# A change to a kernel

A Trainium2 kernel in raw Bass. Each change is traced through the code before it is run; then its result is given, and at the end why.

## The inputs

From the reference program:

~~~python
D_MODEL = 1024
BATCH = 1
SEQ = 256
DEPTH = 2
CHUNK = 64
Q_BLOCK = 128
RMS_EPS = 1e-6
ROPE_THETA = 10000.0
NEG_INF = -1e30
A_HEADS = 16
A_KV_HEADS = 2
A_GROUP = A_HEADS // A_KV_HEADS
A_HEAD_DIM = 64
A_WINDOW = 128
A_WIN_CHUNKS = A_WINDOW // CHUNK
B_HEADS = 8
B_Q_LORA = 384
B_KV_LORA = 256
B_NOPE = 64
B_ROPE = 32
B_V = 64
B_QK = B_NOPE + B_ROPE
D_FF = 4 * D_MODEL
IN_SPLITS = (A_HEADS * A_HEAD_DIM, A_KV_HEADS * A_HEAD_DIM, A_KV_HEADS * A_HEAD_DIM,
             B_Q_LORA, B_KV_LORA + B_ROPE, D_MODEL, D_MODEL)
IN_COLS = sum(IN_SPLITS)
IN_OFFSETS = tuple(int(v) for v in np.cumsum(IN_SPLITS)[:-1])
kernel_name = "hybrid_swa_sink_mla_gated_encoder"
_drawn_inputs = setup_inputs
def setup_inputs(seed: int = 0) -> dict:
    key = jax.random.key(seed)
    ks = jax.random.split(key, 24)
    def w(k, shape, fan_in):
        return jax.random.normal(k, shape, jnp.float32) * fan_in ** -0.5
    def gain(k, n):
        return 1.0 + 0.05 * jax.random.normal(k, (DEPTH, n), jnp.float32)
    x = jax.random.normal(ks[0], (BATCH, SEQ, D_MODEL), jnp.float32)
    positions = jnp.broadcast_to(jnp.arange(SEQ, dtype=jnp.int32)[None, :], (BATCH, SEQ))
    return {
        "x": x,
        "positions": positions,
        "g_mix_pre": gain(ks[1], D_MODEL),
        "g_mix_post": gain(ks[2], D_MODEL),
        "g_mlp_pre": gain(ks[3], D_MODEL),
        "g_mlp_post": gain(ks[4], D_MODEL),
        "w_in": w(ks[5], (DEPTH, D_MODEL, IN_COLS), D_MODEL),
        "b_gate": 0.1 * jax.random.normal(ks[6], (DEPTH, 2, D_MODEL), jnp.float32),
        "sinks": 0.5 * jax.random.normal(ks[7], (DEPTH, A_HEADS), jnp.float32),
        "q_norm": gain(ks[8], B_Q_LORA),
        "kv_norm": gain(ks[9], B_KV_LORA),
        "w_uq": w(ks[10], (DEPTH, B_Q_LORA, B_HEADS * B_QK), B_Q_LORA),
        "w_ukv": w(ks[11], (DEPTH, B_KV_LORA, B_HEADS * (B_NOPE + B_V)), B_KV_LORA),
        "w_oa": w(ks[12], (DEPTH, A_HEADS * A_HEAD_DIM, D_MODEL), A_HEADS * A_HEAD_DIM),
        "w_ob": w(ks[13], (DEPTH, B_HEADS * B_V, D_MODEL), B_HEADS * B_V),
        "w_out": w(ks[14], (DEPTH, D_MODEL, D_MODEL), D_MODEL),
        "w_mlp_in": w(ks[15], (DEPTH, D_MODEL, D_FF), D_MODEL),
        "w_mlp_out": w(ks[16], (DEPTH, D_FF, D_MODEL), D_FF),
    }
def setup_inputs(seed=0):
    import zlib
    import numpy as np
    out = dict(_drawn_inputs(seed))
    spreads = {}
    factors = {'sinks': 8.0}
    for name, (base, spread) in spreads.items():
        noise = np.random.default_rng([zlib.crc32(name.encode()), seed]).standard_normal(out[name].shape)
        drawn = base * np.exp(spread * noise) if base else spread * noise
        out[name] = __import__('jax').numpy.asarray(drawn.astype(out[name].dtype))
    for name, factor in factors.items():
        out[name] = (out[name] * factor).astype(out[name].dtype)
    return out
~~~

## The kernel

This version passes the check below. Parts that the changes do not touch are left out, as marked.

~~~python
from contextlib import ExitStack
import concourse.bass as bass
import numpy as np
from concourse import mybir
F32 = mybir.dt.float32
F32R = mybir.dt.float32r
I32 = mybir.dt.int32
BF16 = mybir.dt.bfloat16
ALU = mybir.AluOpType
ACT = mybir.ActivationFunctionType
AX = mybir.AxisListType.X
P = 128
D = 1024
SEQ = 256
DEPTH = 2
CHUNK = 64
TT = SEQ // P
KD = D // P
EPS = 1e-6
THETA = 10000.0
NEG = -1e30
AH, AKV, AD = 16, 2, 64
AG = AH // AKV
BH, BQL, BKL, BN, BR, BV = 8, 384, 256, 64, 32, 64
BQK = BN + BR
# ... lines 26 to 31 stand in the diff
SCALE_A = AD ** -0.5
SCALE_B = BQK ** -0.5
NCHUNK = SEQ // CHUNK
BK = BQK + NCHUNK
NPAIR = AG // 2
NGAIN = KD + KD + KQ + KV
# ... lines 38 to 44 stand in the diff
NL = len(LOADS)
NP = 2 * NL
RAW = 4
RING = 4
MJ = DFF // COL
L_MLP = 32
L_LOOP = L_MLP + 6
# ... lines 52 to 59 stand in the diff
    return (0, cut) if p % 2 == 0 else (cut, nk)
QUANTA = ([("A", 1, 0, 0, NPAIR), ("A", 0, 0, 0, 8), ("A", 1, 1, NPAIR, NPAIR)]
          + [("A", c, g, NPAIR * g, NPAIR) for g in range(AKV) for c in (2, 3)]
          + [("B", 0, 0, h, 4) for h in (0, 4)] + [("B", 1, 0, h, 2) for h in (0, 2, 4, 6)])
NQ = len(QUANTA)
NA = sum(q[0] == "A" for q in QUANTA)
CONST_STEPS = 10
NROUND = 10
P_STEP = 28
# ... lines 69 to 72 left out
def fill_order():
    out = [("x", t, h) for t in range(TT) for h in range(2)]
    out += [("cq", 0), ("cq", 1), ("angles",), ("ckv",), ("kA",), ("kpe",), ("qpe",)]
# ... lines 76 to 81 left out
FILLS = fill_order()
NF = len(FILLS)
FILL = {name: i for i, name in enumerate(FILLS)}
HI_KINDS = ("x", "cq", "ckv", "mix", "xm", "h")
HI_FILL = {name: i for i, name in enumerate(f for f in FILLS if f[0] in HI_KINDS)}
# ... lines 87 to 93 stand in the diff
SUM_PARTS = [(n, h) for n in SUMS for h in range(2 if n[0] in ("mixpost", "mlppost") else 1)]
NPART = len(SUM_PARTS)
WIDTH = {"x": D, "cq": BQL, "ckv": BKL, "mixpost": D, "xm": D, "mlppost": D}
class Pos:
    def __init__(self, l, j=None):
        self.l, self.j = l, j
    def count(self, per_layer, n, per_j=0):
        value = self.l * per_layer + n
        return value if self.j is None else value + self.j * per_j
class Steps:
    def __init__(self, eng, sem, per_layer=0, per_j=0):
        self.eng, self.sem, self.per_layer, self.per_j, self.n, self.pos = eng, sem, per_layer, per_j, 0, None
# ... lines 106 to 109 left out
def build(nc, x_d, pos_d, g_mix_pre, g_mix_post, g_mlp_pre, g_mlp_post, w_in, b_gate, sinks_d, q_norm,
          kv_norm, w_uq, w_ukv, w_oa, w_ob, w_out, w_mlp_in, w_mlp_out, out_d):
    ctx = ExitStack()
    with ctx:
        def sb(name, shape, dt=F32):
            return ctx.enter_context(nc.sbuf_tensor(name, shape, dt))
        def sem(name):
            return ctx.enter_context(nc.semaphore(name))
        raw = sb("raw", [P, RAW, 4 * COL])
        w_hi = sb("w_hi", [P, RING, 2 * COL], F32R)
        w_lo = sb("w_lo", [P, RING, 2 * COL], F32R)
        s1_both = sb("s1_both", [P, 2, KD, SEQ], F32R)
# ... lines 122 to 131 left out
        latent = sb("latent", [P, TT, BQL + BKL + BR])
        k_a = tok[:, 1, COL:D].rearrange("p (t g c) -> p t g c", t=TT, g=AKV)
# ... lines 134 to 139 left out
        qT_b = sb("qT_b", [BK, BH, SEQ])
# ... lines 141 to 159 left out
        gain_rows, gain_rest = post_g[0:DEPTH * KD, 0, 0:P], post_g[0:DEPTH * (NGAIN - KD), 1, 0:P]
# ... lines 161 to 170 left out
        acc = [ctx.enter_context(nc.psum_tensor(f"acc{i}", [P, COL], F32)) for i in range(4)]
        sc = [ctx.enter_context(nc.psum_tensor(f"sc{i}", [P, COL], F32)) for i in range(2)]
        tp = [ctx.enter_context(nc.psum_tensor(f"tp{i}", [P, COL], F32)) for i in range(2)]
        raw_full = [sem(f"raw_full{i}") for i in range(RAW)]
# ... lines 175 to 181 left out
        x_loaded = [sem(f"x_loaded{t}") for t in range(TT)]
        x_ready = [sem(f"x_ready{t}") for t in range(TT)]
        sums_ready = sem("sums_ready")
        rstd_ready = sem("rstd_ready")
        latent_out = sem("latent_out")
        proj_out = sem("proj_out")
        q_multiplied = sem("q_multiplied")
        angle_rows = sem("angle_rows")
        pool_roped = sem("pool_roped")
# ... lines 191 to 212 left out
        first_loaded = sem("first_loaded")
# ... lines 214 to 216 left out
        rest_loaded = sem("rest_loaded")
# ... lines 218 to 237 left out
        def raw_view(p):
            n, N = p // 2, LOADS[p // 2][2]
            k0, k1 = piece_rows(p)
# ... lines 241 to 247 left out
        def split_view(buf, p):
            k0, k1 = piece_rows(p)
# ... lines 250 to 274 left out
        h_banks = sc + tp
        def q_col(i):
            kind, t, g, h, n = QUANTA[i]
            return t * AKV * NPAIR + h if kind == "A" else TT * AH + t * BH + h
# ... lines 279 to 289 left out
            steps.link(eng.tensor_tensor(tmp, q[:, :, ::-1, :], sn, ALU.mult))
            steps.link(eng.tensor_tensor(q, q, cs, ALU.mult))
            return eng.tensor_tensor(q, q, tmp, ALU.add)
        block = ctx.enter_context(nc.Block())
        @block.sync
# ... lines 295 to 304 stand in the diff
            def load(pos, n, src, wait=True):
                _, nk, N = LOADS[n]
                if wait:
                    raw_free(pos, n)
                sp.dma_start(raw[:, n % RAW, 0:nk * N].rearrange("p (k n) -> p k n", k=nk),
                             src.rearrange("(k p) n -> p k n", p=P)).then_inc(raw_full[n % RAW], 16)
            for l in range(DEPTH):
# ... lines 312 to 318 stand in the diff
                            raw_free(pos, n)
                            for k in range(KQ):
                                sp.dma_start(raw[:, n % RAW, k * BH * (d1 - d0):(k + 1) * BH * (d1 - d0)]
                                             .rearrange("p (h d) -> p h d", h=BH),
                                             heads[:, k, :, d0:d1]).then_inc(raw_full[n % RAW], 16)
                            n += 1
                    for h in range(2):
# ... lines 326 to 339 stand in the diff
                    n += 1
                sp.dma_start(bias_g[:, :], b_gate[l].rearrange("a d -> (a d)").partition_broadcast(P))\
                    .then_inc(bias_loaded, 16)
                for c in range(4):
                    if c == 3:
                        for i, src in enumerate((g_mix_post, g_mlp_post)):
                            sp.dma_start(post_g[:, i, :], src[l].partition_broadcast(P)).then_inc(post_loaded, 16)
                    for h in range(2):
                        load(pos, n, w[h * COL:(h + 1) * COL, C_GATE + c * COL:C_GATE + (c + 1) * COL])
                        n += 1
                for src, h, c in ((w_oa, 0, 0), (w_oa, 1, 0), (w_oa, 0, 1), (w_ob, 0, 0), (w_oa, 1, 1), (w_ob, 0, 1),
                                  (w_out, 0, 0), (w_out, 0, 1), (w_out, 1, 0), (w_out, 1, 1)):
                    load(pos, n, src[l][h * COL:(h + 1) * COL, c * COL:(c + 1) * COL])
                    n += 1
                assert n == L_MLP
                def mlp_in(pos, n, j):
                    for h in range(2):
                        load(pos, n + h, w_mlp_in[l][h * COL:(h + 1) * COL, bass.ts(j, COL)])
                def mlp_out(pos, n, j):
                    for c in range(2):
                        load(pos, n + c, w_mlp_out[l][bass.ts(j, COL), c * COL:(c + 1) * COL])
# ... lines 361 to 363 left out
                with sp.Fori(0, LOOP_J) as j:
# ... lines 365 to 372 left out
            for t in range(TT):
                for c in range(2):
                    sp.wait_ge(x_ready[t], 4 * DEPTH + c + 1)
                    cols = slice(c * COL, (c + 1) * COL)
                    sp.dma_start(out_d[0, t * P:(t + 1) * P, cols], x[:, t, cols]).then_inc(stored[2 * t + c], 16)
            for done in stored:
                sp.wait_ge(done, 16)
        @block.gpsimd
        def _(pool):
# ... lines 382 to 402 left out
            def to_rstd(pos, name):
                c = SUMS[name]
                v = var[:, c:c + 1]
                pool.wait_ge(sums_ready, pos.count(NPART, SUM_PARTS.index((name, 0)) + 1))
                steps.link(g.tensor_tensor(v, sums[:, 0, c:c + 1], norm_k[:, 0], ALU.add))
                if (name, 1) in SUM_PARTS:
                    pool.wait_ge(sums_ready, pos.count(NPART, SUM_PARTS.index((name, 1)) + 1))
                    steps.link(g.tensor_tensor(v, v, sums[:, 1, c:c + 1], ALU.add))
                g.tensor_tensor(rstd[:, c:c + 1], v, norm_k[:, 1], ALU.pow).then_inc(rstd_ready, 1)
            def pool_rope(q, heads, half, t, stride):
                return rope(g, steps, gate_a[:, 1, 0:COL], q, heads, half, t, stride)
# ... lines 414 to 447 left out
            for l in range(DEPTH):
# ... lines 449 to 452 left out
                    to_rstd(pos, ("x", t))
                if l == 0:
                    pool.wait_ge(rstd_ready, TT)
                    chunk_rows(qT_b[BQK:BK, :, :], 0, 0, 1.0, 0.0)
                    chunk_rows(kT_b[BQK:BK, :, :], 1 - NCHUNK, 0, 0.0, NEG)
# ... lines 458 to 464 stand in the diff
                        c = SUMS[(name, t)]
# ... lines 466 to 473 stand in the diff
                    scale = rstd[:, SUMS[("x", t)]:SUMS[("x", t)] + 1].unsqueeze(2).to_broadcast([P, 4, AD // 2])
                    for a, table in enumerate((cost[:, t, :], sint[:, t, 1, :])):
                        ins = g.tensor_tensor(scaled_cs[:, a, t], table.unsqueeze(1).to_broadcast([P, 4, AD // 2]), scale,
# ... lines 477 to 493 stand in the diff
                    pool_rope(qb, BH, BR // 2, t, 2).then_inc(pool_roped, 1)
                    pool.wait_ge(pool_roped, pos.count(6, 2 * POOL_ROPED["qB"] + t + 1))
                pool.wait_ge(bank_done(("kpe",)), bank_turn(pos, ("kpe",)))
                g.tensor_copy(kT_b[BN:BQK, 1:BH, :], kT_b[BN:BQK, 0:1, :].to_broadcast([BR, BH - 1, SEQ]))\
# ... lines 498 to 507 left out
                pool.wait_ge(rstd_ready, pos.count(NSUM, c + 2))
# ... lines 509 to 520 left out
        def _(act):
# ... lines 522 to 530 left out
                s.activation(turns[:, :, :], ang[:, :, :], ACT.Sin, scale=0.5).then_inc(sines, 1)
                act.wait_ge(sines, 2)
                s.activation(neg_m[:, 0:1], turns[:, 0, 0:1], ACT.Exp)
            def hi(pos, upto):
                while state[0] <= upto:
                    p = state[0]
                    n = p // 2
                    if pos.l == 0 and pos.j is None and p == 0:
                        act.wait_ge(first_loaded, 16)
                    elif p % 2 == 0 or p == 1:
                        loads, in_layer = transfers(n)
                        act.wait_ge(raw_full[n % RAW], pos.count(16 * in_layer, 16 * loads, 16))
                    act.wait_ge(piece_used, pos.count(NP, p + 1, 8))
                    src, high = in_order(p, raw_view(p), split_view(w_hi, p))
                    s.copy(high, src).then_inc(hi_ready, 1)
                    state[0] += 1
            def turned_hi(pos, name):
                act.wait_ge(tp_full, pos.count(NF, FILL[name] + 1))
                b, kind = bank(name), name[0]
                if kind == "ckv":
                    for t in range(TT):
                        for k in range(KV):
                            i = 2 * t + k
                            ins = s.activation(s2_hi[:, KQ + k, t * P:(t + 1) * P], b[:, i * P:(i + 1) * P], ACT.Copy,
# ... lines 555 to 557 left out
                h, _, k0, nk, t = stationary(name)
                dst = h[:, k0:k0 + nk, t * P:(t + 1) * P]
                src = b[:, 0:nk * P].rearrange("p (k n) -> p k n", k=nk)
                col = {"x": G_PRE + k0, "xm": G_MLP + k0, "cq": G_QN}.get(kind)
                if col is None:
                    s.activation(dst, src, ACT.Copy, scale=0.5 if kind == "mix" else 1.0).then_inc(tp_hi, 1)
                    return
                for k in range(nk):
                    ins = s.activation(dst[:, k, :], src[:, k, :], ACT.Copy, scale=gain[:, col + k:col + k + 1])
# ... lines 567 to 583 left out
            def nope_copy(dst, h0, src):
                for odd in range(2):
                    ins = s.copy(dst[0:BN, h0 + odd:h0 + 4:2, :],
                                 src[odd * BN:(odd + 1) * BN, :].rearrange("p (h n) -> p h n", h=2))
                ins.then_inc(proj_out, 1)
            def y_high(pos, yi):
                act.wait_ge(pv_done, pos.count(NQ, YLAST[yi] + 1))
                h, _, k0, nk, t = stationary(("y", yi))
                s.copy(h[:, k0:k0 + nk, t * P:(t + 1) * P], acc[2 + yi % 2][:, :].rearrange("p (k n) -> p k n", k=nk))\
                    .then_inc(y_hi, 1)
            def sum_squares(name, part, src):
                c = SUMS[name]
                scale = rstd2_mean[:, name[1]:name[1] + 1] if name[0] == "mlppost" else WIDTH[name[0]] ** -0.5
                return s.activation(squares[:, name[1], part * COL:part * COL + src.free_size()], src, ACT.Square,
                                    scale=scale, accum_out=sums[:, part, c:c + 1])
            def sum_x(pos, name, at):
                act.wait_ge(x_loaded[name[1]], 16)
                act.wait_ge(x_ready[name[1]], pos.count(4, at))
                sum_squares(name, 0, x[:, name[1], :]).then_inc(sums_ready, 1)
            def rs(name):
                c = SUMS[name]
                return rstd[:, c:c + 1]
            def wait_rstd(pos, name):
                act.wait_ge(rstd_ready, pos.count(NSUM, SUMS[name] + 1))
            def used(pos, p, per_j=8):
                act.wait_ge(piece_used, pos.count(NP, RING + p + 1, per_j))
            def post_sums(pos, name, p, between=None):
                t = name[1]
                for c in range(2):
# ... lines 613 to 616 left out
                    sum_squares(name, c, acc[2 * c + t][:, :]).then_inc(sums_ready, 1)
# ... lines 618 to 629 left out
            def h_hi_of(pos, j, k0, p):
                if p is not None:
                    used(pos, p)
                for b in range(2):
                    act.wait_ge(h_ready, pos.count(TT * MJ, TT * j + b + 1, TT))
                    s.copy(s2_hi[:, k0 + 2 * b:k0 + 2 * b + 2, :], bank_of_h(tok, b)).then_inc(h_hi, 1)
            def exps(pos, i):
# ... lines 637 to 642 left out
                for a in range(n):
                    ins = s.activation(probs[:, i % 2, a * w:(a + 1) * w], sc[i % 2][:, a * w:(a + 1) * w],
# ... lines 645 to 648 left out
            for l in range(DEPTH):
                pos = Pos(l)
                if l == 0:
                    act.wait_ge(gains_now, 1)
                    turned_hi(pos, ("x", 0, 0))
                    hi(pos, 1)
                turned_hi(pos, ("x", 0, 1))
                hi(pos, 3)
# ... lines 657 to 659 left out
                    sum_x(pos, ("x", t), 2)
                hi(pos, 6)
                for t in range(TT):
                    act.wait_ge(latent_out, pos.count(2 * TT, t + 1))
                    sum_squares(("cq", t), 0, latent[:, t, 0:BQL]).then_inc(sums_ready, 1)
# ... lines 665 to 678 stand in the diff
                        s.activation(v_ends[early, 1], v[late], ACT.Copy, scale=rs(("x", t))[late])
                        for half, rows in enumerate((early, late)):
# ... lines 681 to 691 stand in the diff
                hi(pos, 20)
                used(pos, 17)
                for t in range(TT):
                    s.copy(gate_b[:, t, 0:BH * BR], sc[0][:, t * BH * BR:(t + 1) * BH * BR]).then_inc(proj_out, 1)
# ... lines 696 to 702 stand in the diff
                hi(pos, 25)
                turned_copy(pos, ("qpe",))
                hi(pos, 26)
                for c, p in ((0, 25), (1, 27)):
                    hi(pos, p + 3 - c)
                    used(pos, p)
                    nope_copy(kT_b, 4 * c, acc[2 * c])
                    for t in range(TT):
                        ins = s.copy(v_b[:, t, 4 * c * BV:4 * (c + 1) * BV], acc[2 * c + 1][:, t * 4 * BV:(t + 1) * 4 * BV])
                    ins.then_inc(proj_out, 1)
                for r in range(NROUND):
                    for i in (2 * r - 1, 2 * r):
# ... lines 715 to 720 left out
                        if i % 2 == 1:
# ... lines 722 to 724 left out
                            hi(pos, P_STEP + 3 + 2 * r)
# ... lines 726 to 794 left out
        def _(dve):
            v = nc.vector
            steps = Steps(dve, vec_step)
            dve.sem_inc(lo_ready, 2 * RAW)
            for done in tp_done:
                dve.sem_inc(done, 1)
# ... lines 801 to 805 left out
            v.tensor_copy(gain[:, 0:KD], gain_all[:, 0, 0:KD]).then_inc(gains_now, 1)
            made = Steps(dve, angle_step)
            def take_rest():
                dve.wait_ge(rest_turned, 1)
                for c, n in GAINS[1:]:
                    ins = v.tensor_copy(gain_all[:, 0:DEPTH, c:c + n],
                                        sc[1][:, DEPTH * (c - KD):DEPTH * (c - KD + n)]
                                        .rearrange("p (l k) -> p l k", l=DEPTH))
                made.link(ins)
                v.tensor_copy(gain[:, KD:NGAIN], gain_all[:, 0, KD:NGAIN]).then_inc(rest_now, 1)
# ... lines 816 to 834 left out
            def lo(pos, upto):
                while state[0] <= upto:
                    p = state[0]
                    dve.wait_ge(hi_ready, pos.count(NP, p + 1, 8))
                    src, high, low = in_order(p, raw_view(p), split_view(w_hi, p).bitcast(F32), split_view(w_lo, p))
                    v.tensor_tensor(low, src, high, ALU.subtract).then_inc(lo_ready, 1)
                    state[0] += 1
            def turned_lo(pos, name):
# ... lines 843 to 854 left out
                h, low, k0, nk, t = stationary(name)
                dst = low[:, k0:k0 + nk, t * P:(t + 1) * P]
                hiv = h[:, k0:k0 + nk, t * P:(t + 1) * P].bitcast(F32)
                src = b[:, 0:nk * P].rearrange("p (k n) -> p k n", k=nk)
# ... lines 859 to 862 left out
                elif col is None:
                    v.tensor_tensor(dst, src, hiv, ALU.subtract).then_inc(bank_done(name), 1)
                else:
                    for k in range(nk):
                        ins = v.scalar_tensor_tensor(out=dst[:, k, :], in0=src[:, k, :],
# ... lines 868 to 870 left out
            def h_lo_of(pos, j, k0):
                for b in range(2):
                    dve.wait_ge(h_hi, pos.count(TT * (MJ - 1), TT * (j - 1) + b + 1, TT))
                    kk = slice(k0 + 2 * b, k0 + 2 * b + 2)
# ... lines 875 to 884 left out
                    ins.then_inc(h_summed, 1)
            def turned_copy(pos, name):
                dve.wait_ge(tp_full, pos.count(NF, FILL[name] + 1))
                i = name[1]
                if i >= 2:
# ... lines 890 to 896 stand in the diff
                        to = slice((a + odd) % 2 * AD, ((a + odd) % 2 + 1) * AD)
                        table = turned_cs[rows, a].rearrange("p (c q) -> p c q", c=NCHUNK).unsqueeze(1)\
                            .to_broadcast([AD, 2, NCHUNK, CHUNK])
                        ins = v.tensor_tensor(qT_a[to, c, :, odd, u].rearrange("p c (x q) -> p x c q", x=2), src[rows], table,
                                              ALU.mult)
                ins.then_inc(q_multiplied, 1)
# ... lines 903 to 912 left out
            def y_low(pos, yi):
                dve.wait_ge(y_hi, pos.count(NY, yi + 1))
                h, low, k0, nk, t = stationary(("y", yi))
                v.tensor_tensor(low[:, k0:k0 + nk, t * P:(t + 1) * P], acc[2 + yi % 2][:, :].rearrange("p (k n) -> p k n", k=nk),
                                h[:, k0:k0 + nk, t * P:(t + 1) * P].bitcast(F32), ALU.subtract).then_inc(y_out, 1)
            def used(pos, p):
                dve.wait_ge(piece_used, pos.count(NP, RING + p + 1))
            def rs(name):
                c = SUMS[name]
                return rstd[:, c:c + 1]
            def wait_rstd(pos, name):
                dve.wait_ge(rstd_ready, pos.count(NSUM, SUMS[name] + 1))
# ... lines 925 to 937 left out
            def gate_logits(pos, c):
                used(pos, P_STEP + 4 * c + 3)
                if c == 0:
                    dve.wait_ge(pool_roped, pos.count(6, 6))
# ... lines 942 to 959 left out
            def update_x(pos, name, which, between=None, before=None):
                t = name[1]
                for c in range(2):
                    if c == 1 and before is not None:
                        before()
                    dve.wait_ge(sums_ready, pos.count(NPART, SUM_PARTS.index((name, c)) + 1))
                    src, dst, gain_row = acc[2 * c + t][:, :], probs[:, c, :], post_g[:, which, c * COL:(c + 1) * COL]
                    if name[0] == "mlppost":
                        ins = v.scalar_tensor_tensor(out=dst, in0=src, scalar=rstd2[:, t:t + 1], in1=gain_row,
                                                     op0=ALU.mult, op1=ALU.mult)
                    else:
                        ins = v.tensor_tensor(dst, src, gain_row, ALU.mult)
# ... lines 972 to 975 left out
                for c in range(2):
                    cols = slice(c * COL, (c + 1) * COL)
                    v.scalar_tensor_tensor(out=x[:, t, cols], in0=probs[:, c, :], scalar=rs(name), in1=x[:, t, cols],
# ... lines 979 to 982 left out
            for l in range(DEPTH):
# ... lines 984 to 986 left out
                if l == 0:
                    dve.wait_ge(gains_now, 1)
                    take_angles()
                    lo(pos, 1)
                    turned(pos, ("x", 0, 0))
                    turned(pos, ("x", 0, 1))
# ... lines 993 to 1006 stand in the diff
                lo(pos, 14)
                turned(pos, ("cq", 0))
                turned(pos, ("cq", 1))
                lo(pos, 18)
                dve.wait_ge(sinks_loaded, pos.count(16, 16))
                for x_ in range(2):
                    rows = slice(x_ * CHUNK, (x_ + 1) * CHUNK)
                    v.tensor_scalar(neg_sink[rows, :].rearrange("p (u o) -> p u o", o=2),
                                    sink_in[rows, :].rearrange("p (u x o) -> p u x o", x=2, o=2)[:, :, x_], -1.0, None, ALU.mult)
                turned(pos, ("ckv",))
                lo(pos, 20)
# ... lines 1018 to 1020 left out
                lo(pos, 22)
                multiply_q(pos, 0, 1)
                lo(pos, 26)
                used(pos, 23)
                multiply_q(pos, 1, 0)
                lo(pos, 28)
                multiply_q(pos, 1, 1)
                lo(pos, 30)
# ... lines 1029 to 1109 left out
        def _(pe):
# ... lines 1111 to 1115 left out
            nc.tensor.transpose(sc[0][:, 0:n], gain_rows[:, :], ident[0:n, 0:n]).then_inc(gains_turned, 1)
# ... lines 1117 to 1119 left out
            def turn_rest():
                pe.wait_ge(rest_loaded, 16 * (len(GAINS) - 1))
                n = DEPTH * (NGAIN - KD)
                nc.tensor.transpose(sc[1][:, 0:n], gain_rest[:, :], ident[0:n, 0:n]).then_inc(rest_turned, 1)
            def turn(pos, name, blocks):
                b = bank(name)
                pe.wait_ge(bank_done(name), pos.count(NF // 2, FILL[name] // 2 + 1))
                for i, src in reversed(list(enumerate(blocks))):
                    rows = src.free_size()
                    ins = nc.tensor.transpose(b[0:rows, i * P:(i + 1) * P], src, ident[:, :])
                ins.then_inc(tp_full, 1)
            def turned(pos, name):
                pe.wait_ge(bank_done(name), bank_turn(pos, name))
            def product(pos, p, k0, stat, banks, start=False, stop=False, tiles=(0, 1), release=True, mark=None,
                        free=None, between=None):
                a, b = piece_rows(p)
                N = LOADS[p // 2][2]
                h, low = stat
                pe.wait_ge(lo_ready, pos.count(NP, 2 * RAW + p + 1, 8))
                wh = split_view(w_hi, p).rearrange("p (k n) -> p k n", k=b - a)
                wl = split_view(w_lo, p).rearrange("p (k n) -> p k n", k=b - a)
                for t in tiles:
                    if free is not None:
                        free(t)
                    tk = slice(t * P, (t + 1) * P)
                    for k in range(b - a):
                        kk = k0 + a + k
                        if k == 0 and between is not None:
                            between()
                        mm(banks[t][:, 0:N], h[:, kk, tk], wh[:, k, :], start=(start and k == 0), stop=False)
                        mm(banks[t][:, 0:N], h[:, kk, tk], wl[:, k, :], start=False, stop=False)
                        ins = mm(banks[t][:, 0:N], low[:, kk, tk], wh[:, k, :], start=False,
                                 stop=(stop and k == b - a - 1))
                if release:
                    ins.then_inc(piece_used, 1)
                elif mark is not None:
                    ins.then_inc(mark, 1)
            s1, s2, yb = (s1_hi, s1_lo), (s2_hi, s2_lo), (yb_hi, yb_lo)
            def turn_x(pos, kind, t, halves=(0, 1)):
                for h in halves:
                    pe.wait_ge(x_half if t == 0 and h == 0 else x_loaded[t], 16)
                    pe.wait_ge(x_ready[t], pos.count(4, (2 if kind == "xm" else 0) + h + 1))
                    turn(pos, (kind, t, h), [x[:, t, (4 * h + k) * P:(4 * h + k + 1) * P] for k in range(4)])
            def first_product(pos, p0, kind, turned0=False):
                N = LOADS[p0 // 2][2]
                def part(t, xs, ws, pieces, first=False, last=False, release=False):
                    for i in pieces:
                        w = split_view(ws, p0 + i).rearrange("p (k n) -> p k n", k=2)
                        if ws is w_lo:
                            pe.wait_ge(lo_ready, pos.count(NP, 2 * RAW + p0 + i + 1))
# ... lines 1170 to 1200 left out
            def turned_product(pos, p, banks, free=None, between=None):
                for i in range(4):
                    if i == 2 and between is not None:
                        between()
                    pe.wait_ge(lo_ready, pos.count(NP, 2 * RAW + p + i + 1, 8))
                    wh, wl = (split_view(w, p + i).rearrange("p (k n) -> p k n", k=2) for w in (w_hi, w_lo))
                    for f in range(4):
                        if i == 0 and f % 2 == 0 and free is not None:
                            free(f // 2)
                        out, cols = banks[f // 2][:, (f % 2) * SEQ:(f % 2 + 1) * SEQ], slice(f * P, (f + 1) * P)
                        for k in range(2):
                            kk = 2 * i + k
                            mm(out, wh[:, k, cols], s1_hi[:, kk, :], start=(i == 0 and k == 0 and f % 2 == 0), stop=False)
                            mm(out, wh[:, k, cols], s1_lo[:, kk, :], start=False, stop=False)
                            ins = mm(out, wl[:, k, cols], s1_hi[:, kk, :], start=False, stop=(i == 3 and k == 1 and f % 2 == 1))
                    ins.then_inc(piece_used, 1)
            def turned_piece(pos, p, stat, k0, banks, block, first, last, free=None, release=True):
                h, low = stat
                a, b = piece_rows(p)
                pe.wait_ge(lo_ready, pos.count(NP, 2 * RAW + p + 1))
                wh, wl = (split_view(w, p).rearrange("p (k n) -> p k n", k=b - a) for w in (w_hi, w_lo))
                for f in range(2 * len(banks)):
                    if first and f % 2 == 0 and free is not None:
                        free(f // 2)
                    out = banks[f // 2][:, (f % 2) * SEQ:(f % 2 + 1) * SEQ]
                    for k in range(b - a):
                        kk = k0 + a + k
                        mm(out, block(wh, k, f), h[:, kk, :], start=(first and k == 0 and f % 2 == 0), stop=False)
                        mm(out, block(wh, k, f), low[:, kk, :], start=False, stop=False)
                        ins = mm(out, block(wl, k, f), h[:, kk, :], start=False, stop=(last and k == b - a - 1 and f % 2 == 1))
                if release:
                    ins.then_inc(piece_used, 1)
            def token_piece(pos, p, stat, k0, bank, cols, first, last):
                h, low = stat
                a, b = piece_rows(p)
                pe.wait_ge(lo_ready, pos.count(NP, 2 * RAW + p + 1))
# ... lines 1237 to 1274 left out
            def values_a(pos, i):
# ... lines 1276 to 1286 left out
                else:
                    pt = probsT[:, i % 2, :].rearrange("p (a e x q) -> p e a x q", a=2, e=2, x=2)
                    for odd in range(2):
                        rows = slice(odd * AD, (odd + 1) * AD)
                        ins = mm(outs[g][rows], v_ends[:, c - 1, g, :], pt[:, odd], start=True, stop=True)
                ins.then_inc(pv_done, 1)
            def values(pos, i):
# ... lines 1294 to 1300 left out
                y = acc[2 + yi % 2]
                for pair in range(n // 2):
                    cols = slice((h // 2 + pair) * P, (h // 2 + pair + 1) * P)
                    for b in range(w // P):
                        for odd in range(2):
                            a = 2 * pair + odd
# ... lines 1307 to 1310 left out
            def projected(pos, name):
                return lambda t: pe.wait_ge(proj_out, pos.count(10, 2 * PROJ[name] + t + 1))
            def gate_free(pos, name):
                return lambda t: pe.wait_ge(gated_out, pos.count(16, 2 * GATED[name] + t + 1))
            pair = [acc[0:2], acc[2:4]]
# ... lines 1316 to 1352 stand in the diff
                                     first, last, free=free, release=False)
                        if first:
                            free(1)
                        token_piece(pos, p, s2, KQ, pair[c][1], lambda w, k: w[:, k, 4 * BN:COL], first, last)
                turned(pos, ("kA",))
                pe.wait_ge(consts_ready, CONST_STEPS)
                for r in range(NROUND):
                    for i in (2 * r - 1, 2 * r):
                        if i < 2:
                            pe.wait_ge(q_multiplied, pos.count(4, 3 if r == 0 else 4))
# ... lines 1363 to 1369 left out
                    for i in (2 * r, 2 * r + 1):
                        p, free = P_STEP + i, None
                        if i % 4 == 0 and i < 16:
                            free = projected(pos, "ukv0") if i == 0 else gate_free(pos, f"g{i // 4 - 1}")
                        if i < 16:
                            product(pos, p, 4 * (i % 4 // 2), s1, pair[0], i % 4 == 0, i % 4 == 3, free=free)
                        else:
                            product(pos, p, 4 * (i % 4 // 2), s2, sc, i % 4 == 0, i % 4 == 3)
# ... lines 1378 to 1411 left out
                def mlp_in_wide(pos, p):
                    for i in range(4):
                        pe.wait_ge(lo_ready, pos.count(NP, 2 * RAW + p + i + 1, 8))
# ... lines 1415 to 1466 left out
~~~

## The check

Each version is built for the chip and then run in the instruction-level simulator with its race detector on. The run must end, and the outputs must be finite and agree with the reference within bounds. A version can fail by a data race, a semaphore race, a deadlock, NaN or inf, wrong values, a read of memory that it has not written, or a refusal by the build. The simulator fills memory that was never written with NaN and refuses most reads of bytes that still belong to an earlier tile.

## Change 1, to the kernel above

~~~diff
--- before.py
+++ after.py
@@ -26,6 +26,7 @@
 DFF = 4 * D
 COL = 512
 KQ, KV = BQL // P, BKL // P
+L_PE, L_CKV = BQL, BQL + BR
 C_Q, C_KV, C_CQ = 0, AH * AD, AH * AD + 2 * AKV * AD
 C_CKV = C_CQ + BQL
 C_GATE = C_CKV + BKL + BR
@@ -38,7 +39,7 @@
 G_PRE, G_MLP, G_QN, G_KVN = 0, KD, 2 * KD, 2 * KD + KQ
 GAINS = ((G_PRE, KD), (G_MLP, KD), (G_QN, KQ), (G_KVN, KV))
 LOADS = (
-    [("cq", 4, BQL)] * 2 + [("ckv", 4, BKL + BR)] * 2 + [("kv", 4, 2 * AKV * AD)] * 2
+    [("cqpe", 4, BQL + BR)] * 2 + [("kvc", 2, 2 * AKV * AD + BKL)] * 4
     + [("q", 4, COL)] * 2 + [("uqp", KQ, BH * BR)] + [("uqn", KQ, COL)] + [("q", 4, COL)] * 2 + [("ukv", KV, COL)] * 2
     + [("gate", 4, COL)] * 8 + [("oa", 4, COL)] * 3 + [("ob", 4, COL)] + [("oa", 4, COL)] + [("ob", 4, COL)]
     + [("out", 4, COL)] * 4 + [("mlp", 4, COL)] * 32)
@@ -52,8 +53,9 @@
 LOOP_J = MJ - 3
 assert NL == 64 and LOADS[L_MLP][0] == "mlp" and LOADS[L_MLP - 1][0] == "out"
 def transfers(n):
-    upto = sum(KQ if LOADS[m][0] in ("uqp", "uqn") else 1 for m in range(n % RAW, n + 1, RAW))
-    return upto, sum(KQ if LOADS[m][0] in ("uqp", "uqn") else 1 for m in range(n % RAW, NL, RAW))
+    def parts(m):
+        return {"uqp": KQ, "uqn": KQ, "cqpe": 2, "kvc": 2}.get(LOADS[m][0], 1)
+    return sum(parts(m) for m in range(n % RAW, n + 1, RAW)), sum(parts(m) for m in range(n % RAW, NL, RAW))
 def piece_rows(p):
     nk = LOADS[p // 2][1]
     cut = (nk + 1) // 2
@@ -87,7 +89,7 @@
 NHI = len(HI_FILL)
 assert NF % 2 == 0
 PROJ = {n: i for i, n in enumerate(("kv", "uqp", "uqn", "ukv0", "ukv1"))}
-POOL_ROPED = {n: i for i, n in enumerate(("kA", "kpe", "qB"))}
+POOL_ROPED = {n: i for i, n in enumerate(("kpe", "kA", "qB"))}
 GATED = {n: i for i, n in enumerate(("g0", "g1", "g2", "g3", "oa0", "ob0", "oa1", "ob1"))}
 SUMS = {n: i for i, n in enumerate((s, t) for s in ("x", "cq", "ckv", "mixpost", "xm", "mlppost") for t in range(TT))}
 NSUM = len(SUMS)
@@ -295,10 +297,16 @@
         def _(sp):
             sp.dma_start(gain_rows[:, :], g_mix_pre.rearrange("l (k p) -> (l k) p", p=P)).then_inc(gains_loaded, 16)
             sp.dma_start(x[:, 0, 0:COL], x_d[0, 0:P, 0:COL]).then_inc(x_half, 16)
+            def load_columns(n, l, row0, k0, k1, done, ranges):
+                width, at = LOADS[n][2], 0
+                for c0, N in ranges:
+                    sp.dma_start(raw[:, n % RAW, k0 * width:k1 * width].rearrange("p (k n) -> p k n", k=k1 - k0)[:, :, at:at + N],
+                                 w_in[l][row0 + k0 * P:row0 + k1 * P, c0:c0 + N].rearrange("(k p) n -> p k n", p=P))\
+                        .then_inc(done, 16)
+                    at += N
+            cq_pe = ((C_CQ, BQL), (C_CKV + BKL, BR))
             for k0, k1 in (piece_rows(0), piece_rows(1)):
-                sp.dma_start(raw[:, 0, k0 * BQL:k1 * BQL].rearrange("p (k n) -> p k n", k=k1 - k0),
-                             w_in[0][k0 * P:k1 * P, C_CQ:C_CQ + BQL].rearrange("(k p) n -> p k n", p=P))\
-                    .then_inc(first_loaded if k0 == 0 else raw_full[0], 16)
+                load_columns(0, 0, 0, k0, k1, first_loaded if k0 == 0 else raw_full[0], cq_pe)
             sp.dma_start(x[:, 0, COL:D], x_d[0, 0:P, COL:D]).then_inc(x_loaded[0], 16)
             def raw_free(pos, n):
                 sp.wait_ge(lo_ready, pos.count(NP, 2 * n + 2, 8))
@@ -312,7 +320,22 @@
                 pos = Pos(l)
                 w = w_in[l]
                 n = 0
-                for c0, N in ((C_CQ, BQL), (C_CKV, BKL + BR), (C_KV, 2 * AKV * AD), (0, COL), (COL, COL)):
+                for h in range(2):
+                    if l > 0 or h > 0:
+                        raw_free(pos, n)
+                        load_columns(n, l, h * COL, 0, 4, raw_full[n % RAW], cq_pe)
+                    if l == 0 and h == 1:
+                        sp.dma_start(x[:, 1, :], x_d[0, P:2 * P, :]).then_inc(x_loaded[1], 16)
+                    n += 1
+                for q in range(4):
+                    raw_free(pos, n)
+                    load_columns(n, l, 2 * q * P, 0, 2, raw_full[n % RAW], ((C_KV, 2 * AKV * AD), (C_CKV, BKL)))
+                    if l == 0 and q == 1:
+                        for src, (c, k) in list(zip((g_mix_pre, g_mlp_pre, q_norm, kv_norm), GAINS))[1:]:
+                            sp.dma_start(gain_rest[DEPTH * (c - KD):DEPTH * (c - KD + k), :],
+                                         src.rearrange("l (k p) -> (l k) p", p=P)).then_inc(rest_loaded, 16)
+                    n += 1
+                for c0, N in ((0, COL), (COL, COL)):
                     if n == 8:
                         heads = w_uq[l].rearrange("(k p) (h d) -> p k h d", p=P, h=BH)
                         for d0, d1 in ((BN, BQK), (0, BN)):
@@ -326,14 +349,7 @@
                         if n == 6:
                             raw_free(pos, n)
                             sp.dma_start(sink_in[:, :], sinks_d[l].partition_broadcast(P)).then_inc(sinks_loaded, 16)
-                        if l > 0 or n > 0:
-                            load(pos, n, w[h * COL:(h + 1) * COL, c0:c0 + N], wait=n != 6)
-                        if l == 0 and n == 1:
-                            sp.dma_start(x[:, 1, :], x_d[0, P:2 * P, :]).then_inc(x_loaded[1], 16)
-                        if l == 0 and n == 3:
-                            for src, (c, k) in list(zip((g_mix_pre, g_mlp_pre, q_norm, kv_norm), GAINS))[1:]:
-                                sp.dma_start(gain_rest[DEPTH * (c - KD):DEPTH * (c - KD + k), :],
-                                             src.rearrange("l (k p) -> (l k) p", p=P)).then_inc(rest_loaded, 16)
+                        load(pos, n, w[h * COL:(h + 1) * COL, c0:c0 + N], wait=n != 6)
                         n += 1
                 for c in range(2):
                     load(pos, n, w_ukv[l][:, c * COL:(c + 1) * COL])
@@ -458,7 +474,7 @@
                     for half in range(2):
                         consts.link(g.memset(v_first[half * CHUNK:(half + 1) * CHUNK, :, (1 - half) * AD:(2 - half) * AD], 0.0))
                     assert consts.n == CONST_STEPS
-                for name, c0, N in (("cq", 0, BQL), ("ckv", BQL, BKL)):
+                def scale_latents(name, c0, N):
                     for t in range(TT):
                         to_rstd(pos, (name, t))
                     for t in range(TT):
@@ -466,8 +482,9 @@
                         pool.wait_ge(rstd_ready, pos.count(NSUM, c + 1))
                         rows = latent[:, t, c0:c0 + N]
                         g.tensor_tensor(rows, rows, rstd[:, c:c + 1].to_broadcast([P, N]), ALU.mult).then_inc(latent_scaled, 1)
+                scale_latents("cq", 0, BQL)
                 if l == 0:
-                    pool.wait_ge(rstd_ready, 3 * TT)
+                    pool.wait_ge(rstd_ready, 2 * TT)
                     tables()
                 pool.wait_ge(rstd_ready, pos.count(NSUM, TT))
                 for t in range(TT):
@@ -477,17 +494,18 @@
                                               ALU.mult)
                 ins.then_inc(angle_rows, 1)
                 for t in range(TT):
+                    pool.wait_ge(latent_out, pos.count(2 * TT, t + 1))
+                    kp = latent[:, t, L_PE:L_PE + BR]
+                    pool_rope(kp.rearrange("p (h c d) -> p h c d", h=1, c=2), 1, BR // 2, t, 2).then_inc(pool_roped, 1)
+                    pool.wait_ge(pool_roped, pos.count(6, 2 * POOL_ROPED["kpe"] + t + 1))
+                for t in range(TT):
                     pool.wait_ge(proj_out, pos.count(10, 2 * PROJ["kv"] + t + 1))
                     halves = k_a[:, t, :, :].rearrange("p h (u c d) -> p h u c d", u=2, c=2)
                     steps.link(pool_rope(halves[:, :, 0], AKV, AD // 2, t, 1))
                     g.tensor_copy(halves[:, :, 1, 0], halves[:, :, 0, 1])
                     g.tensor_scalar(halves[:, :, 1, 1], halves[:, :, 0, 0], -1.0, None, ALU.mult).then_inc(pool_roped, 1)
-                    pool.wait_ge(pool_roped, pos.count(6, t + 1))
-                for t in range(TT):
-                    pool.wait_ge(latent_out, pos.count(2 * TT, TT + t + 1))
-                    kp = latent[:, t, BQL + BKL:BQL + BKL + BR]
-                    pool_rope(kp.rearrange("p (h c d) -> p h c d", h=1, c=2), 1, BR // 2, t, 2).then_inc(pool_roped, 1)
-                    pool.wait_ge(pool_roped, pos.count(6, 2 * POOL_ROPED["kpe"] + t + 1))
+                    pool.wait_ge(pool_roped, pos.count(6, 2 * POOL_ROPED["kA"] + t + 1))
+                scale_latents("ckv", L_CKV, BKL)
                 for t in range(TT):
                     pool.wait_ge(proj_out, pos.count(10, 2 * PROJ["uqp"] + t + 1))
                     qb = gate_b[:, t, 0:BH * BR].rearrange("p (h c d) -> p h c d", h=BH, c=2)
@@ -665,14 +683,10 @@
                 hi(pos, 10)
                 if l == 0:
                     take_sines()
-                hi(pos, 11)
-                for t in range(TT):
-                    act.wait_ge(latent_out, pos.count(2 * TT, TT + t + 1))
-                    sum_squares(("ckv", t), 0, latent[:, t, BQL:BQL + BKL]).then_inc(sums_ready, 1)
                 hi(pos, 14)
                 used(pos, 11)
                 for t in range(TT):
-                    v = acc[t][:, AKV * AD:2 * AKV * AD].rearrange("p (g d) -> p g d", g=AKV)
+                    v = acc[2 + t][:, AKV * AD:2 * AKV * AD].rearrange("p (g d) -> p g d", g=AKV)
                     early, late = slice(0, CHUNK), slice(CHUNK, P)
                     s.activation(v_ends[:, 2 * t], v, ACT.Copy, scale=rs(("x", t)))
                     if t == 0:
@@ -681,11 +695,14 @@
                             s.activation(v_first[rows, :, half * AD:(half + 1) * AD], v[early], ACT.Copy, scale=rs(("x", t))[early])
                     else:
                         s.activation(v_ends[late, 1], v[early], ACT.Copy, scale=rs(("x", t))[early])
-                    s.activation(k_a[:, t, :, 0:AD], acc[t][:, 0:AKV * AD].rearrange("p (g d) -> p g d", g=AKV), ACT.Copy,
+                    s.activation(k_a[:, t, :, 0:AD], acc[2 + t][:, 0:AKV * AD].rearrange("p (g d) -> p g d", g=AKV), ACT.Copy,
                                  scale=rs(("x", t))).then_inc(proj_out, 1)
                 act.wait_ge(rest_now, 1)
                 turned_hi(pos, ("cq", 0))
                 turned_hi(pos, ("cq", 1))
+                for t in range(TT):
+                    act.wait_ge(latent_out, pos.count(2 * TT, TT + t + 1))
+                    sum_squares(("ckv", t), 0, latent[:, t, L_CKV:L_CKV + BKL]).then_inc(sums_ready, 1)
                 hi(pos, 18)
                 turned_copy(pos, ("angles",))
                 turned_hi(pos, ("ckv",))
@@ -696,7 +713,7 @@
                 hi(pos, 22)
                 used(pos, 19)
                 for u in range(2):
-                    nope_copy(qT_b, 4 * u, acc[u])
+                    nope_copy(qT_b, 4 * u, acc[2 + u])
                 hi(pos, 23)
                 turned_copy(pos, ("kA",))
                 turned_copy(pos, ("kpe",))
@@ -890,7 +907,7 @@
                     dve.wait_ge(pv_done, pos.count(NQ, i - 1))
                 v.tensor_copy(probsT[:, i % 2, :], bank(name)[:, :]).then_inc(bank_done(name), 1)
             def multiply_q(pos, c, u):
-                src = (acc[2:4], sc)[c][u][:, :].rearrange("p (x c q) -> p x c q", x=2, c=NCHUNK)
+                src = (acc[0:2], sc)[c][u][:, :].rearrange("p (x c q) -> p x c q", x=2, c=NCHUNK)
                 for odd in range(2):
                     rows = slice(odd * AD, (odd + 1) * AD)
                     for a in range(2):
@@ -993,14 +1010,14 @@
                 lo(pos, 3)
                 turned(pos, ("x", 1, 0))
                 turned(pos, ("x", 1, 1))
-                for n0, (c0, N, pair, p) in enumerate(((0, BQL, 0, 3), (BQL, BKL + BR, 1, 7))):
+                for n0, (c0, N, pair, p, at) in enumerate(((0, BQL + BR, 0, 3, 0), (L_CKV, BKL, 1, 11, 2 * AKV * AD))):
                     lo(pos, p + 3)
                     if n0 == 0:
                         for t in range(TT):
                             wait_rstd(pos, ("x", t))
                     used(pos, p)
                     for t in range(TT):
-                        v.tensor_scalar(latent[:, t, c0:c0 + N], acc[2 * pair + t][:, 0:N], rs(("x", t)), None,
+                        v.tensor_scalar(latent[:, t, c0:c0 + N], acc[2 * pair + t][:, at:at + N], rs(("x", t)), None,
                                         ALU.mult).then_inc(latent_out, 1)
                     if l == 0 and n0 == 0:
                         take_rest()
@@ -1316,37 +1333,38 @@
             for l in range(DEPTH):
                 pos = Pos(l)
                 first_product(pos, 0, "x", turned0=l > 0)
-                for i, p in enumerate(range(4, 8)):
-                    product(pos, p, 4 * (i // 2), s1, pair[1], i == 0, i == 3)
-                    if l == 0 and i == 0:
+                for i, p in enumerate(range(4, 12)):
+                    product(pos, p, 2 * (i // 2), s1, pair[1], i == 0, i == 7)
+                    if l == 0 and i == 4:
                         turn_rest()
                 def latent_free(n):
                     return lambda t: pe.wait_ge(latent_out, pos.count(2 * TT, n * TT + t + 1))
-                for i, p in enumerate(range(8, 12)):
-                    product(pos, p, 4 * (i // 2), s1, pair[0], i == 0, i == 3, free=latent_free(0) if i == 0 else None)
                 for t in range(TT):
                     pe.wait_ge(latent_scaled, pos.count(2 * TT, t + 1))
                     turn(pos, ("cq", t), [latent[:, t, k * P:(k + 1) * P] for k in range(KQ)])
-                turned_product(pos, 12, pair[1], free=latent_free(1))
+                turned_product(pos, 12, pair[0], free=latent_free(0))
                 pe.wait_ge(angle_rows, pos.count(1, 1))
                 turn(pos, ("angles",), [scaled_cs[:, a, t].rearrange("p r i -> p (r i)") for a in range(2) for t in range(TT)])
                 pe.wait_ge(latent_scaled, pos.count(2 * TT, 2 * TT))
-                turn(pos, ("ckv",), [latent[:, t, BQL + k * P:BQL + (k + 1) * P] for t in range(TT) for k in range(KV)])
+                turn(pos, ("ckv",), [latent[:, t, L_CKV + k * P:L_CKV + (k + 1) * P] for t in range(TT) for k in range(KV)])
+                def latents_and_keys(t):
+                    latent_free(1)(t)
+                    projected(pos, "kv")(t)
                 for p in (16, 17):
                     token_piece(pos, p, s2, 0, sc[0], lambda w, k: w[:, k, :], p == 16, p == 17)
                 for p in (18, 19):
-                    turned_piece(pos, p, s2, 0, pair[0], lambda w, k, f: w[:, k, f * P:(f + 1) * P], p == 18, p == 19,
-                                 free=projected(pos, "kv"))
-                pe.wait_ge(pool_roped, pos.count(6, 2 * POOL_ROPED["kpe"] + 2))
+                    turned_piece(pos, p, s2, 0, pair[1], lambda w, k, f: w[:, k, f * P:(f + 1) * P], p == 18, p == 19,
+                                 free=latents_and_keys)
+                pe.wait_ge(pool_roped, pos.count(6, 2 * POOL_ROPED["kA"] + 2))
                 turn(pos, ("kA",), [k_a[:, t, g, :] for g in range(AKV) for t in range(TT)])
-                turn(pos, ("kpe",), [latent[:, t, BQL + BKL:BQL + BKL + BR] for t in range(TT)])
+                turn(pos, ("kpe",), [latent[:, t, L_PE:L_PE + BR] for t in range(TT)])
                 pe.wait_ge(proj_out, pos.count(10, 2 * PROJ["uqp"] + 2))
                 def turn_q_pe():
                     pe.wait_ge(pool_roped, pos.count(6, 2 * POOL_ROPED["qB"] + 2))
                     turn(pos, ("qpe",), [gate_b[:, t, b * P:(b + 1) * P] for b in range(2) for t in range(TT)])
                 turned_product(pos, 20, sc, between=turn_q_pe)
                 turned(pos, ("ckv",))
-                for c, free in enumerate((projected(pos, "uqn"), lambda t: pe.wait_ge(q_multiplied, pos.count(4, t + 1)))):
+                for c, free in enumerate((lambda t: pe.wait_ge(q_multiplied, pos.count(4, t + 1)), projected(pos, "uqn"))):
                     for p in (24 + 2 * c, 25 + 2 * c):
                         first, last = p % 2 == 0, p % 2 == 1
                         turned_piece(pos, p, s2, KQ, pair[c][0:1], lambda w, k, f: w[:, k, f * P:(f + 1) * P],
~~~

### Trace

1. Hunks in order.
   - Constants: `L_PE, L_CKV` = 384, 416, so the latent row becomes cq, pe, ckv.
   - `LOADS`: two `cqpe` (4 rows, 416 columns), four `kvc` (2 rows, 512 columns).
   - `transfers`: two DMAs for each new kind.
   - `POOL_ROPED`: kpe and kA swap.
   - sync: `load_columns`, two DMAs per call, into `first_loaded` and `raw_full`; new load loops.
   - Pool: `scale_latents` as a function; rope order kpe, kA; ckv scaled after these two; tables wait `2 * TT`.
   - ACT: keys and values from `acc[2 + t]`, ckv squares moved later, `nope_copy` from `acc[2 + u]`.
   - DVE: `multiply_q` from `acc[0:2]`; latent copies of 416 and 256 columns.
   - PE: one eight-piece product into `pair[1]`, `turned_product` 12 into `pair[0]`, changed frees.

2. Shapes. A `cqpe` slot uses 4·416 = 1664 of 2048 raw elements, and a piece 832 of 1024. A `kvc` slot uses 1024, a piece 512. A product with N = 512 fp32 fills one 2 KiB bank exactly. The latent width 384+256+32 = 672 equals `L_CKV + BKL`. These close.

3. Does the new product cover all rows? `piece_rows` for nk = 2 gives (0,1), (1,2). With `2 * (i // 2)`, i = 0 gives kk 0, i = 3 gives 2+1 = 3, i = 7 gives 6+1 = 7. The loads start at row `2 * q * P`, q = 0..3, so row blocks match. `start` is on i = 0 and `stop` on i = 7. The bank holds k at 0:128, v at 128:256, ckv at 256:512; DVE reads at `2 * AKV * AD` = 256. Closed.

4. Load counts: six loads still precede the q loads, so n = 6 at `for c0, N in ((0, COL), ...)`. n = 8 still meets the `w_uq` branch, and `L_MLP` stays 32. `gain_rest` is loaded at q = 1, which is n = 3, as it was. PE turns it at i = 4, p = 8, which is later than n = 3, so no wait circle there.

5. `raw_full` counts. `transfers(0)[0]` = 2, so ACT at p = 1, layer 0, waits for 32. The layer-0 call for piece 1 sends two DMAs into `raw_full[0]`, 32 in all. In layer 1 the call `load_columns(n, l, h * COL, 0, 4, ...)` also adds 32. Slot 1 at n = 1: 32, and n = 5 brings 64, with `transfers(5)[0]` = 4. The per-layer total uses the same `parts`. These agree.

6. `first_loaded`. Question: does its wait follow the doubled DMAs? The loop calls `load_columns(0, 0, 0, k0, k1, first_loaded if k0 == 0 else raw_full[0], cq_pe)`. For k0 = 0 the inner loop runs twice: columns C_CQ of width 384 to positions 0:384, then C_CKV+BKL of width 32 to 384:416, each `.then_inc(done, 16)`. `first_loaded` therefore ends at 32, where one DMA used to give 16. The waiting line is `act.wait_ge(first_loaded, 16)` in `hi`, for layer 0 and p = 0, and the diff does not alter it.
   At 16 the wait can be met by the first DMA alone, by the second alone, or by a mix of engine completions from both. The Trainium skill's DMA page says that DMAs on one queue are not ordered in completion, and warns that two in flight on one semaphore let a wait pass early; only the full count proves landing. The second DMA's increments are thus unordered with this wait, and the next line, `s.copy(high, src)`, reads all 2·416 columns of piece 0, the 32 pe columns included.

7. Does anything else order that read? ACT first waits for `gains_now` and `turned_hi(pos, ("x", 0, 0))`, which follow `gain_rows`, `x_half` and the PE turn; none of these follows the pe-column DMA. `raw_full[0]` is waited on only at p = 1, after the copy of p = 0, and belongs to other DMAs. DVE's `lo` for piece 0 waits only for `hi_ready`. No printed line closes it. Timing may well have both transfers landed by then, so NaN is unlikely, but the order is missing on every schedule.

8. Pool order and `pool_roped`: kpe gives 1, 2; kA 3, 4; qB 5, 6. PE waits for 4 before turning kA and kpe, which covers both, and for 6 before qpe. The fill order is not changed, and PE still turns kA before kpe. Closed.

9. Could moving the ckv scaling make a circle? Pool ckv needs `sums_ready` from ACT after `turned_hi(("cq", 1))`. That needs PE's cq turns, which need `latent_scaled` 2, sent by `scale_latents("cq", ...)` first. Pool's kA rope needs `proj_out` kv, sent by ACT after `used(pos, 11)`, before the cq copies. PE then runs pieces 12 to 15; the `lo` of 15 follows `hi` 15 in `hi(pos, 18)`, which needs piece 14 used at most. PE's ckv turn comes after these. No circle.

10. Banks. `turned_product` 12 into `acc[0:2]` waits `latent_free(0)`, the cq copies by DVE. Pieces 18 and 19 into `acc[2:4]` wait for both the ckv copies and the key copies. Piece 24 into `acc[0:2]` waits `q_multiplied` 1 and 2, which read `acc[0]` and `acc[1]`. Piece 26 into `acc[2:4]` waits `uqn`, whose ACT copies read `acc[2]` and `acc[3]`. Closed. The key copy by ACT and the latent copy by DVE both read `acc[2 + t]` after `used(pos, 11)`. Question: may two engines read one bank at once? The Trainium skill's PSUM page calls a ScalarE read with a VectorE read on one bank and quadrant a collision. DVE reads columns 256:512 after `lo(pos, 14)` and ACT reads 0:256 after `hi(pos, 14)`. No printed wait separates them, so this is a second exposure, possible under the check's bank conflict clause, and it comes after step 6.

11. Ranking. The first thing met is the wait on `first_loaded`, at the very start of layer 0: two DMAs raise one semaphore to 32 while the wait asks for 16. A detector would name the wait itself before the unordered read of `raw`, so a semaphore race is the forecast, with a data race (the raw read, or the two-engine reads of `acc[2 + t]`) as the next likeliest.

Verdict before the run: it fails with a semaphore race (chance of passing: 5 in 100).

### Result

The version failed with a semaphore race.

~~~text
SemaphoreRace: Activation (I-916) waits for semaphore $145 first_loaded >= 16, which can be met by SP (I-54) (incremented it to 16) and also by SP (I-55) (incremented it to 32): on hardware the wait may pass after either.
~~~

## Trying a fix

Step 6 found it: I-54 and I-55, SP's two transfers, raise `first_loaded` to 16 and 32; I-916 must await 32. Step 4 missed a wait circle: `turn_rest` follows piece 8, `take_rest` precedes `lo` 7. Step 10's shared-bank reads also need `latent_out`.

~~~diff
--- before.py
+++ after.py
@@ -555,5 +555,5 @@
                     n = p // 2
                     if pos.l == 0 and pos.j is None and p == 0:
-                        act.wait_ge(first_loaded, 16)
+                        act.wait_ge(first_loaded, 32)
                     elif p % 2 == 0 or p == 1:
                         loads, in_layer = transfers(n)
@@ -687,4 +687,5 @@
                 used(pos, 11)
                 for t in range(TT):
+                    act.wait_ge(latent_out, pos.count(2 * TT, TT + t + 1))
                     v = acc[2 + t][:, AKV * AD:2 * AKV * AD].rearrange("p (g d) -> p g d", g=AKV)
                     early, late = slice(0, CHUNK), slice(CHUNK, P)
@@ -1336,5 +1337,5 @@
                 for i, p in enumerate(range(4, 12)):
                     product(pos, p, 2 * (i // 2), s1, pair[1], i == 0, i == 7)
-                    if l == 0 and i == 4:
+                    if l == 0 and i == 2:
                         turn_rest()
                 def latent_free(n):
~~~

Only the full 32 admits piece 0. At `i == 2` PE needs `lo` 6, which DVE issues before `take_rest`; the gain loads need only initial credits. ACT's new wait follows `hi(pos, 14)`, which DVE's `lo(pos, 14)` needs, so it makes no circle, and it separates both readers of each bank. The other doubled transfers already count through `transfers`. The left-out `in_order` and angle steps remain the main risk. Chance of passing: 85 in 100.

The patched version passed the check.

The pass confirms that the three hunks together run clean in the simulator; the patched version was not run on a chip. It cures the `first_loaded` race. No run tested the `turn_rest` or `latent_out` hunk alone. Given up are the turn after piece 8, now after piece 6, and the overlap of ACT's and DVE's reads of one bank. ACT's later, equal `latent_out` wait before the ckv squares is now redundant.

## Why change 1 failed

The rule comes from the Trainium skill's DMA page: two DMAs in flight on one semaphore can let a wait pass before both have landed; only the full count shows that. Before the change one DMA raised `first_loaded`, so 16 was its full count. The larger count restores the order itself. On a chip the copy may read raw bytes that have not landed; whether stale bytes would appear was not run.

The trace in hindsight. The forecast of a semaphore race was right, and step 6 decided it. Its words "the next line" are loose: the `piece_used` wait and the `in_order` line stand between the wait and the copy. The body of `in_order` is not printed.

Step 4 is false in "so no wait circle there". In layer 0 DVE runs `lo` only through piece 6 before `take_rest()` waits for `rest_turned`, while PE turned that only after piece 8, whose product and the one before it need `lo` of pieces 7 and 8. By the printed code that is a certain deadlock behind the reported race; it was not run by itself. Before the change PE turned after piece 4. The patched version turns after piece 6, which `lo(pos, 6)` has already covered. Step 11's ranking leaves out this deadlock.

Step 10's collision doubt stands in the printed code and was not run alone; the patched version orders ACT's reads after DVE's. Step 10 is false in "the check's bank conflict clause": the check as printed lists no such clause. The first result settles only `first_loaded`. Step 7's timing remark was a guess.

To carry over. When one DMA is split into several on the same semaphore, recount every wait on that semaphore, special first-trip waits included. When a PE step moves later in a piece loop, check that the engine waiting for it has already produced every piece that PE needs first.
